# A change to a kernel

A Trainium2 kernel in raw Bass. Each change is traced through the code before it is run; then its result is given, and at the end why.

## The inputs

From the reference program:

~~~python
D_MODEL = 1024
BATCH = 1
SEQ = 512
DEPTH = 2
MLA_HEADS = 4
MLA_Q_LORA = 384
MLA_KV_LORA = 256
MLA_NOPE_DIM = 128
MLA_ROPE_DIM = 64
MLA_V_DIM = 128
MLA_WIDTH = MLA_HEADS * MLA_V_DIM
ROPE_THETA = 10000.0
Q_BLOCK = 128
MLSTM_HEADS = 4
MLSTM_HEAD_DIM = 64
MLSTM_WIDTH = MLSTM_HEADS * MLSTM_HEAD_DIM
MLSTM_CONV = 5
MLSTM_CHUNK = 64
FNET_GROUPS = 4
FNET_GROUP_DIM = 64
FNET_WIDTH = FNET_GROUPS * FNET_GROUP_DIM
MIX_WIDTH = MLA_WIDTH + MLSTM_WIDTH + FNET_WIDTH
IN_SPLITS = (MLA_Q_LORA, MLA_KV_LORA, MLA_ROPE_DIM, MLSTM_WIDTH, MLSTM_WIDTH, MLSTM_WIDTH, 4 * MLSTM_HEADS, FNET_WIDTH)
D_IN = MLA_Q_LORA + MLA_KV_LORA + MLA_ROPE_DIM + 3 * MLSTM_WIDTH + 4 * MLSTM_HEADS + FNET_WIDTH
D_FF = 2816
PLE_DIM = 256
EPS = 1e-6
HEAD_DIM = 64
A_Q_HEADS = 8
A_KV_HEADS = 2
WINDOW = 128
ROPE_DIM = HEAD_DIM // 4
ROPE_THETA_2 = 500000.0
B_HEADS = 4
B_DK = 64
B_DV = 64
C_HEADS = 4
C_DK = 64
C_DV = 64
CONV_WIDTH = 4
CHUNK = 64
C_CONV_CH = C_HEADS * (2 * C_DK + C_DV)
def setup_inputs(seed=0):
    out = dict(first_inputs(seed))
    for name, value in second_inputs(seed + 1).items():
        if name != "x":
            out[name + "_2"] = value
    return out
def setup_inputs(seed=0):
    import zlib
    import numpy as np
    out = dict(_drawn_inputs(seed))
    spreads = {}
    factors = {'ffn1_norm': 4.462,
     'mix_norm': 2.796,
     'mla_q_norm': 8.0,
     'mla_kv_norm': 8.0,
     'mlstm_conv_b': 2.794,
     'mlstm_i_bias': 8.0,
     'mlstm_head_norm': 8.0,
     'mlstm_skip': 8.0,
     'fnet_b': 3.896,
     'ffn2_norm': 5.568,
     'ple_gate_norm': 8.0,
     'ple_post_norm': 4.555,
     'norm_mix_2': 2.685,
     'attn_q_norm_2': 8.0,
     'attn_k_norm_2': 8.0,
     'attn_sinks_2': 200.0,
     'hgrn_out_norm_2': 7.925,
     'gdn_a_log_2': 3.366,
     'gdn_out_norm_2': 7.901,
     'norm_ffn_2': 5.479}
    for name, (base, spread) in spreads.items():
        noise = np.random.default_rng([zlib.crc32(name.encode()), seed]).standard_normal(out[name].shape)
        drawn = base * np.exp(spread * noise) if base else spread * noise
        out[name] = __import__('jax').numpy.asarray(drawn.astype(out[name].dtype))
    for name, factor in factors.items():
        out[name] = (out[name] * factor).astype(out[name].dtype)
    return out
~~~

## The kernel

This version passes the check below. Parts that the changes do not touch are left out, as marked.

~~~python
import math
from contextlib import ExitStack
import numpy as np
import concourse.bass as bass
from concourse import mybir
F32 = mybir.dt.float32
F32R = mybir.dt.float32r
I32 = mybir.dt.int32
ALU = mybir.AluOpType
ACT = mybir.ActivationFunctionType
AX = mybir.AxisListType
P = 128
# ... lines 13 to 19 left out
HD = 64
# ... lines 21 to 26 left out
def constant_columns():
# ... lines 28 to 30 left out
    out = {"ident": np.eye(P, dtype=f), "heads": same64.astype(f)}
# ... lines 32 to 52 left out
    c = np.arange(HD)
    ang = 2 * np.pi * ((c[:, None] * c[None, :]) % HD) / HD
    z = np.zeros((P, P), f)
    dc, ds = z.copy(), z.copy()
    for b in (0, HD):
        dc[b:b + HD, b:b + HD] = np.cos(ang)
        ds[b:b + HD, b:b + HD] = -np.sin(ang)
# ... lines 60 to 65 left out
    pairs_of = np.zeros((36, NORMS + 2, 2, HD), f)
# ... lines 67 to 105 left out
PAR1 = {"ffn1_norm": 8, "mix_norm": 8, "q_norm": 3, "kv_norm": 2, "conv_w": 10, "conv_b": 2, "i_bias": 1,
        "f_bias": 1, "head_norm": 2, "skip": 2, "fnet_b": 2, "ffn2_norm": 8, "gate_norm": 8, "post_norm": 8}
PAR2 = {"norm_mix": 8, "q_norm": 1, "k_norm": 1, "sinks": 8, "hgrn_norm": 1, "conv_w": 24, "a_log": 1,
        "dt_bias": 1, "gdn_norm": 1, "norm_ffn": 8, "ada_b": 48}
# ... lines 110 to 120 left out
def program(nc, t, where, ctx):
    def sb(name, shape, dt=F32):
        return ctx.enter_context(nc.sbuf_tensor(name, shape, dt))
    c1, n1 = columns_of(PAR1)
    c2, n2 = columns_of(PAR2)
# ... lines 126 to 143 left out
    ps = [ctx.enter_context(nc.psum_tensor(f"ps{i}", [P, S], F32)) for i in range(8)]
# ... lines 145 to 147 left out
    SPLIT = 2 * DT * S
    REST = 13064
    SPARE = 1810
    HD_AT, REST_AT = 0, SPLIT
    X_AT = SPLIT + REST
    HL_AT = X_AT + SPLIT
# ... lines 154 to 160 left out
    class Stage:
        last = None
        count = 0
        def __init__(self):
            self.held = ExitStack()
            self.sems = {}
            Stage.count += 1
# ... lines 168 to 194 left out
    class Order:
        def __init__(self, eng, sem):
            self.eng, self.sem, self.count = eng, sem, 0
# ... lines 198 to 204 left out
    class Space:
        def __init__(self, at, size):
            self.at, self.end = at, at + size
        def copy(self):
            return Space(self.at, self.end - self.at)
# ... lines 210 to 219 left out
    def C(name, rows=None, a=0, b=None):
        at, width, r = where[name]
        return cst[0:(rows or r), at + a:at + (width if b is None else b)]
# ... lines 223 to 228 left out
    def col(l, table, name, k=0, rows=P):
        at, width = table[name]
        src = parg if table is cg else par1[:, l, :] if table is c1 else par2[:, l, :]
        return src[0:rows, at + k:at + k + 1]
    def cond(k):
        return col(0, cg, "cond", k)
    def products(bank, lhs, rhs, kt):
        for k in range(kt):
            mm = T.matmul(bank, lhs(k), rhs(k), start=(k == 0), stop=(k == kt - 1))
        return mm
    def split_products(bank, lhs_hi, lhs_lo, rhs_hi, rhs_lo, kt, before=None, first=True, last=True):
# ... lines 240 to 246 left out
    class Split:
        def __init__(self, name, at, kt=DT):
            self.hi = aliased(name + "_hi", [P, kt, S], at)
            self.lo = aliased(name + "_lo", [P, kt, S], at + kt * S)
    class Ring:
        def __init__(self, items):
            self.items = items
            self.hi = aliased("w_hi", [P, HL, CW], HL_AT)
            self.lo = aliased("w_lo", [P, HL, CW], HL_AT + HL * CW)
            self.landed = [ctx.enter_context(nc.semaphore(f"w_landed{b}")) for b in range(RAW)]
            self.high_done, self.low_done, self.used = [ctx.enter_context(nc.semaphore(s)) for s in
                                                        ("w_high_done", "w_low_done", "w_used")]
            self.taken = 0
            self.next_high = self.next_low = 0
            self.limit = 0
# ... lines 262 to 269 left out
        def load(self, sp, n):
            if n >= len(self.items):
                return
            src, size = self.items[n]
# ... lines 274 to 276 left out
            if len(src.shape) == 3:
                dst = dst.rearrange("p (k m) -> p k m", k=src.shape[1])
            sp.dma_start(dst, src).then_inc(self.landed[n % RAW], 16)
# ... lines 280 to 298 left out
        def ready(self, pe, n):
# ... lines 300 to 303 left out
    xs = Split("xs", X_AT)
# ... lines 305 to 319 left out
    def weight_items():
        items = []
        def columns(src, count):
            for j in range(count):
                items.append((src[:, j * CW:(j + 1) * CW], CW))
# ... lines 325 to 332 left out
        def pairs_of(src, l, count):
            for g in range(count // 2):
                columns(src[l, g, :, :], 2)
# ... lines 336 to 355 left out
    class Emit:
        def __init__(self, st, tag, gains, dst):
            self.gains, self.dst = gains, dst
            self.high, self.squares, self.added, self.ready = [st.sem(tag + n) for n in ("_high", "_squares", "_added", "_ready")]
        def act(self, act, k):
            if self.dst:
                A.activation(self.dst.hi[:, k, :], h[:, k, :], ACT.Copy, scale=self.gains[k]).then_inc(self.high, 1)
# ... lines 363 to 365 left out
        def dve(self, dve, k):
            if self.dst:
                dve.wait_ge(self.high, k + 1)
                V.scalar_tensor_tensor(out=self.dst.lo[:, k, :], in0=h[:, k, :], scalar=self.gains[k],
                                       in1=self.dst.hi[:, k, :].bitcast(F32), op0=ALU.mult, op1=ALU.subtract).then_inc(self.ready, 1)
# ... lines 371 to 379 left out
        def tile_wait(self, pe):
            return lambda k: pe.wait_ge(self.ready, k + 1)
        def summed(self, pe):
            pe.wait_ge(self.added, DT)
    class ShiftEmit(Emit):
        def __init__(self, st, tag, gains, shifts, dst, whole):
            super().__init__(st, tag, gains, dst)
            self.shifts, self.whole = shifts, whole
            self.sums, self.rooted, self.scaled = [st.sem(tag + n) for n in ("_sums", "_rooted", "_scaled")]
        def act(self, act, k):
            A.activation(sq[:, k % 2, :], h[:, k, :], ACT.Square).then_inc(self.squares, 1)
            A.activation(self.whole[:, k, :], h[:, k, :], ACT.Copy, scale=self.gains[k])
# ... lines 392 to 395 left out
        def pe(self, pe):
            self.summed(pe)
            T.matmul(ps[6][:, :], ones(P), hsq[:, :], start=True, stop=True).then_inc(self.sums, 1)
# ... lines 399 to 404 left out
        def dve_finish(self, dve):
            dve.wait_ge(self.rooted, 1)
            for k in range(DT + 1):
                if k < DT:
                    V.scalar_tensor_tensor(out=self.whole[:, k, :], in0=root, scalar=self.shifts[k], in1=self.whole[:, k, :],
                                           op0=ALU.mult, op1=ALU.add).then_inc(self.scaled, 1)
                if k >= 1:
                    dve.wait_ge(self.high, k)
                    V.tensor_tensor(self.dst.lo[:, k - 1, :], self.whole[:, k - 1, :], self.dst.hi[:, k - 1, :].bitcast(F32),
                                    ALU.subtract).then_inc(self.ready, 1)
    class Rstd:
        def __init__(self, st, tag, source):
            self.source = source
            self.shifted = isinstance(source, ShiftEmit)
            self.sums, self.rooted, self.inverted = [st.sem(tag + n) for n in ("_sums", "_rooted", "_inverted")]
        def pe(self, pe, consts=None):
            if consts:
                pe.wait_ge(consts, 16)
            if not self.shifted:
                self.source.summed(pe)
                T.matmul(ps[6][:, :], ones(P), hsq[:, :], start=True, stop=True).then_inc(self.sums, 1)
# ... lines 426 to 434 left out
    class Norm:
        def __init__(self, st, name, src, dst, gains, width, space, bank, lhs=None):
            self.src, self.dst, self.gains, self.width = src, dst, gains, width
            self.lhs = ones(P) if lhs is None else lhs
            self.k = len(src)
            self.bank = bank
            self.sq = space.get(2, S)
            self.acc = space.get(S)
            self.root = self.acc if self.k > 1 else self.sq[:, 1, :]
            self.rstd = space.get(S)
# ... lines 445 to 449 left out
            self.ready = st.sem(name + "_ready")
        def square(self, act):
            for k in range(self.k):
                if k >= 2:
                    act.wait_ge(self.added, max(1, k - 2))
                A.activation(self.sq[:, k % 2, :], self.src[k], ACT.Square).then_inc(self.squares, 1)
# ... lines 456 to 462 left out
        def act(self, act):
            self.square(act)
            self.take_root(act)
        def take_root(self, act):
            act.wait_ge(self.summed, 1)
            A.activation(self.root, self.bank, ACT.Sqrt, scale=1.0 / self.width, bias=C("eps")) \
             .then_inc(self.rooted, 1)
        def pe(self, pe):
            if self.k > 1:
                pe.wait_ge(self.added, self.k - 1)
            else:
                pe.wait_ge(self.squares, 1)
            T.matmul(self.bank, self.lhs, self.acc if self.k > 1 else self.sq[:, 0, :], start=True, stop=True) \
             .then_inc(self.summed, 1)
        def dve(self, dve):
            self.add(dve)
            self.invert(dve)
            self.dve_finish(dve)
        def invert(self, dve):
            dve.wait_ge(self.rooted, 1)
            V.reciprocal(self.rstd, self.root).then_inc(self.inverted, 1)
        def dve_finish(self, dve):
            dve.wait_ge(self.inverted, 1)
            for k in range(self.k):
                V.scalar_tensor_tensor(out=self.dst[k], in0=self.src[k], scalar=self.gains[k], in1=self.rstd,
                                       op0=ALU.mult, op1=ALU.mult).then_inc(self.ready, 1)
    class Prepare:
        def __init__(self, st, emit):
            self.emit = emit
            self.landed = [st.sem(f"x_landed{k}") for k in range(DT)]
            self.small = st.sem("small_landed")
            self.wide, self.consts = st.sem("wide_landed"), st.sem("consts_landed")
# ... lines 495 to 521 left out
    class Tables:
        def __init__(self, st, wide):
            self.wide = wide
            self.reduced, self.turned = st.sem("rope_reduced"), st.sem("rope_turned")
            self.bounds_in, self.bounds_out = st.sem("bounds_in"), st.sem("bounds_out")
            self.cond_ready = st.sem("cond_ready")
            self.order = Order(V, st.sem("rope_order"))
# ... lines 529 to 584 left out
    class Adaptive:
        def __init__(self, st, l, half):
            self.l, self.half = l, half
            self.landed, self.scaled, self.added, self.used, self.summed = [
                st.sem(f"a{l}{half}_{n}") for n in ("landed", "scaled", "added", "used", "summed")]
# ... lines 590 to 611 left out
        def pe(self, pe):
            pe.wait_ge(self.added, 2 * NADA)
            for j in range(24):
                mm = T.matmul(ps[7][:, j:j + 1], ada_acc[:, j * P:(j + 1) * P], C("one"), start=True, stop=True)
            mm.then_inc(self.summed, 1)
# ... lines 617 to 619 left out
    class Embed:
        def __init__(self, st, l):
            self.l = l
            self.done, self.copied, self.squares, self.added = [st.sem("e_" + n) for n in ("done", "copied", "squares", "added")]
            self.sums, self.rooted, self.inverted = [st.sem("e_" + n) for n in ("sums", "rooted", "inverted")]
        def pe(self, pe, n):
            ring.ready(pe, n)
            for j in range(DT):
                if j % 4 == 0:
                    ring.ready(pe, n + 1 + j // 4)
                if j >= 2:
                    pe.wait_ge(self.copied, j - 1)
                w_ = lambda part: lambda k: part[:, (n + 1 + j // 4) % HL, k * S + (j % 4) * P:k * S + (j % 4 + 1) * P]
                p_ = ring.tile(ring.hi, n, S), ring.tile(ring.lo, n, S)
                split_products(ps[4 + j % 2][:, :], w_(ring.hi), w_(ring.lo), p_[0], p_[1], 2) \
                    .then_inc(self.done if j < DT - 1 else ring.used, 1 if j < DT - 1 else 3)
# ... lines 636 to 649 left out
        def act_root(self, act):
            act.wait_ge(self.sums, 1)
            A.activation(e_rstd, ps[7][:, :], ACT.Sqrt, scale=1.0 / D, bias=C("eps")).then_inc(self.rooted, 1)
# ... lines 653 to 660 left out
        def dve_invert(self, dve):
            dve.wait_ge(self.rooted, 1)
            V.reciprocal(e_rstd, e_rstd).then_inc(self.inverted, 1)
            dve.wait_ge(self.inverted, 1)
        def dve_scale(self, dve, j):
            V.scalar_tensor_tensor(out=e_at[:, j, :], in0=e_at[:, j, :], scalar=col(self.l, c1, "post_norm", j), in1=e_rstd,
                                   op0=ALU.mult, op1=ALU.mult)
    class FeedForward:
        def __init__(self, st, tag, x, hid, source, emit, scales, adaptive=None, embed=None, tables=None, consts=None, store=False):
            self.x, self.hid, self.source, self.emit, self.scales = x, hid, source, emit, scales
            self.adaptive, self.embed, self.tables, self.consts, self.store = adaptive, embed, tables, consts, store
            self.count = 2 * FT + len(CHUNKS) * DT + (3 if embed else 0)
            self.n0 = ring.take(self.count)
            self.norm = Rstd(st, tag, source)
            self.gate_read, self.silu_ready, self.up_read, self.hid_high, self.hid_ready = [
                st.sem(tag + n) for n in ("_gate_read", "_silu", "_up_read", "_hid_high", "_hid")]
            self.down_read, self.h_updated = st.sem(tag + "_down_read"), st.sem(tag + "_h_updated")
            if store:
                self.stored = st.sem(tag + "_stored")
# ... lines 680 to 689 left out
        def pe(self, pe):
            n = self.n0
            for c, (t0, nt) in enumerate(CHUNKS):
                for j in range(t0, t0 + nt):
                    for a in range(2):
                        ring.ready(pe, n)
# ... lines 696 to 708 left out
                for o in range(DT):
                    if self.adaptive and c == len(CHUNKS) - 1 and o == 4:
                        self.adaptive.pe(pe)
                    ring.ready(pe, n)
# ... lines 713 to 720 left out
        def act(self, act):
            n = self.n0
            for c, (t0, nt) in enumerate(CHUNKS):
                for j in range(t0, t0 + nt):
# ... lines 725 to 739 left out
                    if self.embed and j == E_AFTER + 1:
                        self.embed.act_root(act)
# ... lines 742 to 755 left out
        def dve(self, dve):
            n = self.n0
            for c, (t0, nt) in enumerate(CHUNKS):
                for j in range(t0, t0 + nt):
# ... lines 760 to 781 left out
                    if self.embed and j == E_AFTER + 1:
                        self.embed.dve_invert(dve)
                    if self.embed and E_AFTER + 1 < j < E_AFTER + 6:
                        for i in range(2):
                            self.embed.dve_scale(dve, 2 * (j - E_AFTER - 2) + i)
# ... lines 787 to 792 left out
                    V.scalar_tensor_tensor(out=tmp[:, o % 2, :], in0=ps[4 + o % 2][:, :], scalar=self.scales[o], in1=R[:, :],
                                           op0=ALU.mult, op1=ALU.mult).then_inc(self.down_read, 1)
                    dve.wait_ge(self.down_read, DT * c + o + 1)
                    V.tensor_tensor(h[:, o, :], h[:, o, :], tmp[:, o % 2, :], ALU.add).then_inc(self.h_updated, 1)
                    ring.low(dve, n + HL)
                    if c == len(CHUNKS) - 1 and self.emit:
                        self.emit.dve(dve, o)
                    n += 1
            if self.adaptive:
                self.adaptive.dve(dve)
# ... lines 803 to 830 stand in the diff
            for p in range(2):
# ... lines 832 to 838 stand in the diff
                dve.wait_ge(self.gate_ready, p + 1)
                dve.wait_ge(self.skipped, p + 1)
                V.tensor_tensor(yv[:, 4 + p, :], self.src[:, p, :], self.mo[:, p, :], ALU.mult).then_inc(self.ready, 1)
    class LateDelta(LateHeads):
# ... lines 843 to 856 stand in the diff
        BANKS = (4, 5, 2, 3, 4, 5, 4, 5)
        def __init__(self, st, emit, late, gates=None):
            self.emit, self.gates, self.late = emit, gates, late
            self.n0 = ring.take(DT)
            self.high, self.low, self.h_updated = [st.sem("out_" + n) for n in ("high", "low", "h_updated")]
            self.early = [k for k in range(DT) if k not in late.tiles]
            self.order = self.early + list(late.tiles)
        def sp(self, sp):
            for i in range(DT):
                ring.load(sp, self.n0 + i + RAW)
        def part(self, pe, j, tiles, first, last):
            n = self.n0 + j
            w_hi, w_lo = ring.tile(ring.hi, n), ring.tile(ring.lo, n)
            return split_products(ps[self.BANKS[j]][:, :], lambda i: w_hi(tiles[i]), lambda i: w_lo(tiles[i]),
                                  lambda i: ys.hi[:, tiles[i], :], lambda i: ys.lo[:, tiles[i], :], len(tiles),
# ... lines 872 to 881 stand in the diff
                ring.ready(pe, self.n0 + j)
                pe.wait_ge(self.h_updated, j - 3 if j < 6 else j - 1)
                self.part(pe, j, self.order, True, True).then_inc(ring.used, 1)
            if isinstance(self.emit, ShiftEmit):
                self.emit.pe(pe)
        def act_high(self, act, i):
            A.activation(ys.hi[:, self.order[i], :], yv[:, self.order[i], :], ACT.Copy).then_inc(self.high, 1)
        def act(self, act):
# ... lines 890 to 903 stand in the diff
                act.wait_ge(self.late.ready, i + 1)
                self.act_high(act, 6 + i)
            for j in range(DT):
                ring.high(act, self.n0 + j + HL)
                act.wait_ge(self.h_updated, j + 1)
                self.emit.act(act, j)
            if isinstance(self.emit, ShiftEmit):
                self.emit.act_finish(act)
        def dve_low(self, dve, i):
            k = self.order[i]
            dve.wait_ge(self.high, i + 1)
            V.tensor_tensor(ys.lo[:, k, :], yv[:, k, :], ys.hi[:, k, :].bitcast(F32), ALU.subtract).then_inc(self.low, 1)
        def dve(self, dve):
            self.dve_low(dve, 0)
            ring.low(dve, self.n0)
# ... lines 919 to 928 stand in the diff
            for j in range(DT):
                dve.wait_ge(ring.used, self.n0 + j + 1)
                V.scalar_tensor_tensor(out=h[:, j, :], in0=ps[self.BANKS[j]][:, :], scalar=self.gates[j] if self.gates else 1.0,
                                       in1=h[:, j, :], op0=ALU.mult, op1=ALU.add).then_inc(self.h_updated, 1)
                ring.low(dve, self.n0 + j + HL)
                dve.wait_ge(self.h_updated, j + 1)
                self.emit.dve(dve, j)
            if isinstance(self.emit, ShiftEmit):
                self.emit.dve_finish(dve)
    class GateEmbed:
        def __init__(self, st, x, source, emit, down_read):
            self.x, self.source, self.emit, self.down_read = x, source, emit, down_read
            self.n0 = ring.take(DT)
            self.norm = Rstd(st, "ple", source)
            self.read, self.sig, self.gated, self.h_updated = [st.sem("ple_" + n) for n in ("read", "sig", "gated", "h_updated")]
# ... lines 944 to 946 left out
        def pe(self, pe):
            for j in range(DT):
                n = self.n0 + j
                ring.ready(pe, n)
# ... lines 951 to 988 left out
    class FinalShift(ShiftEmit):
        def __init__(self, st, tag, gains, shifts, dst, whole):
            super().__init__(st, tag, gains, shifts, dst, whole)
            self.weights = st.sem(tag + "_weights")
# ... lines 993 to 1002 left out
        def act(self, act, k):
# ... lines 1004 to 1006 left out
            A.activation(self.whole[:, k, :], h[:, k, :], ACT.Copy, scale=self.gains[k])
# ... lines 1008 to 1011 left out
    class FinalNorm:
        def __init__(self, st):
            self.squares, self.added, self.summed, self.rooted, self.inverted, self.scaled, self.done = [
                st.sem("final" + n) for n in ("_squares", "_added", "_summed", "_rooted", "_inverted", "_scaled", "_done")]
# ... lines 1016 to 1038 left out
        def pe(self, pe, j):
            if j == 8:
                pe.wait_ge(self.added, DT)
                T.matmul(ps[5][:, :], ones(P), hsq[:, :], start=True, stop=True).then_inc(self.summed, 1)
        def pool(self, pool):
            pool.wait_ge(self.inverted, 1)
            for k in range(DT):
                G.tensor_scalar(h[:, k, :], h[:, k, :], col(0, cg, "final_norm", k), None, ALU.mult).then_inc(self.scaled, 1)
# ... lines 1047 to 1052 left out
    def modulation(dve, order):
        for l in range(DEPTH):
            ab = c2["ada_b"][0]
            order.done(V.tensor_tensor(modc[l], ada[:, l, :], par2[:, l, ab:ab + 48], ALU.add))
            for dst, name, at in ((gain_m[l], "norm_mix", 8), (gain_f[l], "norm_ffn", 32)):
                g0 = c2[name][0]
                order.done(V.scalar_tensor_tensor(out=dst, in0=modc[l][:, at:at + 8], scalar=1.0, in1=par2[:, l, g0:g0 + 8],
                                                  op0=ALU.add, op1=ALU.mult))
    class Project:
        def __init__(self, st, x, source, count, width):
            self.x, self.source, self.count, self.width = x, source, count, width
            self.n0 = ring.take(count + 4)
            self.norm = Rstd(st, "in", source)
            self.copied, self.row_sums, self.row_rooted, self.rows_inverted = [
                st.sem("in_" + n) for n in ("copied", "row_sums", "row_rooted", "rows_inverted")]
            self.spread = st.sem("in_spread")
        def pe(self, pe):
            for j in range(self.count):
                n = self.n0 + j
                ring.ready(pe, n)
# ... lines 1073 to 1086 left out
            for i in range(4):
                n = self.n0 + self.count + i
                ring.ready(pe, n)
# ... lines 1090 to 1108 left out
        def act_rows(self, act, parts):
            act.wait_ge(self.rows_inverted, 1)
            act.wait_ge(ring.used, self.n0 + self.count + 4)
            for j in range(2):
                for dst, src in parts(j):
                    A.activation(dst, src, ACT.Copy, scale=rowsum[:, 1, j:j + 1])
        def dve_finish(self, dve, parts):
            dve.wait_ge(self.rows_inverted, 1)
            dve.wait_ge(ring.used, self.n0 + self.count + 4)
            for j in range(2, 4):
                for dst, src in parts(j):
                    V.tensor_scalar(dst, src, rowsum[:, 1, j:j + 1], None, ALU.mult)
    class Project1(Project):
        def __init__(self, st, l, m, x, source, space):
            super().__init__(st, x, source, 11, S)
            cq, ckv = m[1], m[2]
            self.nq = Norm(st, "nq", [cq[:, k, :] for k in range(3)], [cq[:, k, :] for k in range(3)],
                           [col(l, c1, "q_norm", k) for k in range(3)], 384, space, ps[6][:, :])
            self.nk = Norm(st, "nk", [ckv[:, k, :] for k in range(2)], [ckv[:, k, :] for k in range(2)],
                           [col(l, c1, "kv_norm", k) for k in range(2)], 256, space, ps[7][:, :])
# ... lines 1129 to 1151 left out
        def act(self, act):
            y, cq, ckv, kr, mx, mo, gi, gf, vz, uq, ukv = self.m
            for j in range(self.count + 4):
# ... lines 1155 to 1159 left out
                if j == 4:
                    act.wait_ge(self.copied, 3)
                    self.nq.square(act)
                if j == 6:
                    act.wait_ge(self.copied, 5)
                    self.nk.square(act)
                if j == 8:
                    self.nq.take_root(act)
                    self.nk.take_root(act)
            act.wait_ge(self.spread, 1)
            for rows_, bias, r in ((gi, "i_bias", 0), (gf, "f_bias", 64)):
                A.activation(rows_[0:32, :], kr_tmp[r:r + 32, :], ACT.Identity, bias=col(self.l, c1, bias)[0:32, :])
                A.activation(rows_[32:36, :], kr_tmp[r + 32:r + 36, ::-1], ACT.Identity, bias=col(self.l, c1, bias)[32:36, :])
            self.act_rows(act, self.parts)
        def dve(self, dve):
# ... lines 1175 to 1177 left out
            for j in range(self.count):
                if j == 0:
# ... lines 1180 to 1182 left out
                    for i in range(2):
                        V.memset(vz[:, :, 3 * HD * i + HD:3 * HD * i + 2 * HD], 1.0)
# ... lines 1185 to 1195 left out
                if j == 9:
                    self.nq.invert(dve)
                    self.nq.dve_finish(dve)
                if j == 10:
                    self.nk.invert(dve)
                    self.nk.dve_finish(dve)
            for j in range(self.count, self.count + 4):
                ring.low(dve, self.n0 + j + HL)
            self.dve_finish(dve, self.parts)
    def mixer1_buffers():
        m = Space(REST_AT, REST)
# ... lines 1207 to 1213 left out
        a, b = Space(REST_AT, maps - REST_AT), Space(maps, m.end - 2 * S - maps)
# ... lines 1215 to 1217 left out
    def work_space():
        return Space(HD_AT + DT * S, SPLIT - DT * S), Space(X_AT, WORDS - X_AT)
# ... lines 1220 to 1233 left out
    def mixer1_attention(l, m, work):
# ... lines 1235 to 1246 left out
        with Stage() as st:
# ... lines 1248 to 1313 left out
            def _(act):
                for j in range(14):
# ... lines 1316 to 1323 left out
                    if j == 5:
                        for c in range(2):
                            act.wait_ge(conv_ready, c + 1)
                            A.activation(xc[:, c, :], conv[:, c, :], ACT.Silu, bias=col(l, c1, "conv_b", c)).then_inc(xc_ready, 1)
# ... lines 1328 to 1331 left out
                for j in range(4):
                    act.wait_ge(done, 15 + j)
                    A.activation(qk[:, j // 2, j % 2, :], ps[(14 + j) % 4][:, :], ACT.Copy, scale=HD ** -0.5 if j < 2 else 1.0) \
# ... lines 1335 to 1350 left out
            def _(dve):
# ... lines 1352 to 1354 left out
                for c in range(2):
                    w_ = lambda k: col(l, c1, "conv_w", 5 * c + k)
# ... lines 1357 to 1372 left out
                for m, (dst, src) in enumerate(((rows_a, a), (rows_m, F), (rows_t, M))):
                    if m == 2:
                        dve.wait_ge(gate_out, 3)
                    V.tensor_copy(dst[0:32, :], src[0:32, :]).then_inc(zeroed, 1)
                    dve.wait_ge(zeroed, m + 1)
                    V.tensor_copy(dst[32:36, :], src[32:36, ::-1]).then_inc(rows_ready, 1)
# ... lines 1379 to 1401 left out
    def mixer1_mlstm(l, m, work, spectrum):
# ... lines 1403 to 1410 left out
        hsum = sp_.get(2, S)
# ... lines 1412 to 1420 left out
        with Stage() as st:
# ... lines 1422 to 1449 left out
            def fourier_copy(act, j):
# ... lines 1451 to 1453 left out
                else:
                    ins = A.activation(y[:, j, :], ps[4][:, :], ACT.Identity, bias=col(l, c1, "fnet_b", j - 6))
# ... lines 1456 to 1472 left out
            def _(pe):
# ... lines 1474 to 1477 left out
                for s_, (g, j) in enumerate(steps):
# ... lines 1479 to 1509 left out
                    at = 3 * HD * p + HD * e
                    T.matmul(sums(q, e)[:, r], vz[:, j, at:at + P], wgt[:, s_ % 4, r], start=(k == 0), stop=(k == ST - 1)) \
                     .then_inc(used, 1)
            def evacuate(act, q, e):
# ... lines 1514 to 1516 left out
                top, bottom = slice(0, HD), slice(HD, P)
# ... lines 1518 to 1553 left out
            def invert(dve, q, cols):
                V.reciprocal(dens[q % 2][:, cols], dens[q % 2][:, cols]).then_inc(inverted, 1)
            @st.block.vector
            def _(dve):
                order = Order(dve, st.sem("dve_order"))
                for s_ in range(len(steps) + 1):
# ... lines 1560 to 1581 left out
                    if 1 <= q < NP and 3 <= i <= 6:
                        invert(dve, q - 1, slice((i - 3) * PIECE, (i - 2) * PIECE))
                q = NP - 1
                bound(dve, order, q)
                invert(dve, q, slice(0, S))
# ... lines 1587 to 1589 left out
                V.tensor_tensor(hsum[:, 1, :], hsum[:, 1, :], nums[q % 2], ALU.add)
            @st.block.gpsimd
            def _(pool):
                order = Order(pool, st.sem("pool_order"))
                for s_, (g, j) in enumerate(steps):
# ... lines 1595 to 1599 left out
                    if q and i == 2 * ST - 1:
# ... lines 1601 to 1603 left out
                        if d == 0:
                            G.tensor_tensor(hsum[:, p, :], nums[q % 2], dens[q % 2], ALU.mult).then_inc(dir_ready, 1)
                        else:
                            order.done(G.tensor_tensor(nums[q % 2], nums[q % 2], dens[q % 2], ALU.mult))
                            pool.wait_ge(dir_ready, q)
                            G.tensor_tensor(hsum[:, p, :], hsum[:, p, :], nums[q % 2], ALU.add).then_inc(dir_ready, 1)
        return hsum, xc, mo
    def mixer2_buffers():
        m = Space(REST_AT, REST)
# ... lines 1613 to 1624 left out
    low = Space(HD_AT + DT * S, SPLIT - DT * S)
    cv, taps = low.get(6, S), low.get(2, S)
    early = Space(HD_AT, DT * S)
    head_sq, head_root, head_rstd, rope_tmp = early.get(5, S), early.get(S), early.get(S), early.get(S)
    spare = Space(SPARE_AT, SPARE)
# ... lines 1630 to 1637 left out
    class HeadNorms:
        def __init__(self, st, tag, x, gains, width, space=None, bank=ps[6]):
            self.x, self.gains, self.width, self.n, self.bank = x, gains, width, len(x), bank
            self.sq, self.root, self.rstd = ((space.get(2, S), space.get(S), space.get(S)) if space
                                             else (head_sq, head_root, head_rstd))
            self.rows = slice(0, 2 * self.n)
            self.squares, self.summed, self.rooted, self.inverted, self.spread, self.ready = [
                st.sem(tag + name) for name in ("_squares", "_summed", "_rooted", "_inverted", "_spread", "_ready")]
        def act_square(self, act, r):
            A.activation(self.sq[:, r, :], self.x[r], ACT.Square).then_inc(self.squares, 1)
        def pe_sums(self, pe):
            for r in range(self.n):
                pe.wait_ge(self.squares, r + 1)
                mm = T.matmul(self.bank[self.rows, :], C("heads_in", P, 2 * NORMS * r, 2 * NORMS * r + 2 * self.n), self.sq[:, r, :],
                              start=(r == 0), stop=(r == self.n - 1))
            mm.then_inc(self.summed, 1)
        def act_root(self, act):
            act.wait_ge(self.summed, 1)
            A.activation(self.root[self.rows, :], self.bank[self.rows, :], ACT.Sqrt, scale=1.0 / self.width,
                         bias=C("eps")[self.rows, :]).then_inc(self.rooted, 1)
        def dve_invert(self, dve, cols=slice(0, S)):
            dve.wait_ge(self.rooted, 1)
            V.reciprocal(self.rstd[self.rows, cols], self.root[self.rows, cols]).then_inc(self.inverted, 1)
        def pe_spread(self, pe, r, bank, pieces=1):
            pe.wait_ge(self.inverted, pieces)
            T.matmul(ps[bank][:, :], pick_pair(2 * self.n, r), self.rstd[self.rows, :], start=True, stop=True) \
             .then_inc(self.spread, 1)
        def dve_scale(self, dve, r, bank):
            dve.wait_ge(self.spread, r + 1)
            V.scalar_tensor_tensor(out=self.x[r], in0=self.x[r], scalar=self.gains[r], in1=ps[bank][:, :],
                                   op0=ALU.mult, op1=ALU.mult).then_inc(self.ready, 1)
    class Project2(Project):
        def __init__(self, st, l, x, source, final=None):
            super().__init__(st, x, source, 20, 384)
# ... lines 1672 to 1683 left out
            self.l2 = HeadNorms(st, "l2", [cv[:, c, :] for c in range(4)], [HD ** -0.5 if c < 2 else 1.0 for c in range(4)], 1.0)
            self.xr = [aq[:, j, :] for j in range(4)] + [ak[:, P:P + S]]
            self.win = HeadNorms(st, "win", self.xr, [col(l, c2, "q_norm" if r < 4 else "k_norm") for r in range(5)], HD)
# ... lines 1687 to 1689 left out
        def pool(self, pool):
            order = Order(pool, self.conv_order)
            for c in range(4, 6):
                w_ = lambda k: col(self.l, c2, "conv_w", 4 * c + k)
# ... lines 1694 to 1702 left out
        def pe_after(self, pe, j):
            if self.final:
                self.final.pe(pe, j)
            if j == 9:
                self.l2.pe_sums(pe)
# ... lines 1708 to 1717 left out
            if j == 12:
                pe.wait_ge(self.eg_ready, 2)
                pe.wait_ge(self.cols_ready, 1)
                for r in range(4):
                    self.l2.pe_spread(pe, r, 4 + r)
            if j == 13:
                pe.wait_ge(self.l2.ready, 3)
                self.win.pe_sums(pe)
            if j == 15:
                pe.wait_ge(self.l2.ready, 4)
                for r in range(4):
                    self.win.pe_spread(pe, r, 4 + r)
            if j == 16:
                pe.wait_ge(self.win.ready, 1)
                self.win.pe_spread(pe, 4, 4)
                for r in range(3):
                    pe.wait_ge(self.win.ready, r + 2 if r < 2 else 4)
                    T.matmul(ps[5 + r][:, :], C("rot_win"), self.xr[r], start=True, stop=True).then_inc(self.turned, 1)
            if j == 17:
                pe.wait_ge(self.rotated, 1)
                T.matmul(ps[5][:, :], C("rot_win"), self.xr[3], start=True, stop=True).then_inc(self.turned, 1)
                pe.wait_ge(self.win.ready, 5)
# ... lines 1740 to 1742 left out
        def act_after(self, act, j):
# ... lines 1744 to 1749 left out
            if j == 7:
                act.wait_ge(self.copied, 7)
                A.activation(rowc[R4, :], rowc[R4, :], ACT.Sigmoid).then_inc(self.g_out, 1)
                A.activation(nega[R4, 0:1], col(l, c2, "a_log", 0, 4), ACT.Exp).then_inc(self.g_out, 1)
                A.activation(rowg[R4, :], rowg[R4, :], ACT.Identity, bias=col(l, c2, "dt_bias", 0, 4)).then_inc(self.g_out, 1)
            if j == 8:
# ... lines 1756 to 1760 left out
                for r in range(4):
                    self.l2.act_square(act, r)
            if j == 10:
                act.wait_ge(self.rows_ready, 1)
                self.l2.act_root(act)
# ... lines 1766 to 1774 left out
            if j == 12:
                act.wait_ge(self.copied, 12)
                act.wait_ge(self.l2.summed, 1)
                for r in range(5):
                    self.win.act_square(act, r)
            if j == 13:
                act.wait_ge(self.l2.inverted, 1)
                self.win.act_root(act)
# ... lines 1783 to 1793 left out
        def dve_after(self, dve, j):
# ... lines 1795 to 1801 left out
            if j < 4:
                w_ = lambda k: col(self.l, c2, "conv_w", 4 * j + k)
# ... lines 1804 to 1823 left out
            if j == 11:
                self.l2.dve_invert(dve)
                dve.wait_ge(self.cols_ready, 3)
                order.done(V.tensor_tensor(ecol[:, :, 8:12], ecol[:, :, 0:4], dcols[:, :, 0:4], ALU.mult))
            if j == 12:
                for r in range(4):
                    self.l2.dve_scale(dve, r, 4 + r)
            if j == 13:
                dve.wait_ge(self.l2.ready, 4)
# ... lines 1833 to 1838 left out
            if j == 14:
                self.win.dve_invert(dve)
            if j == 15:
                for r in range(4):
                    self.win.dve_scale(dve, r, 4 + r)
            if j == 16:
                self.win.dve_scale(dve, 4, 4)
# ... lines 1846 to 1878 left out
        def dve(self, dve):
# ... lines 1880 to 1900 left out
            self.dve_finish(dve, self.parts)
# ... lines 1902 to 1911 left out
    def mixer2(l):
        B_AT = X_AT
        b_space = Space(X_AT, 2 * SPLIT)
# ... lines 1915 to 1918 left out
        ytop = Space(HD_AT + 4 * S, 4 * S)
# ... lines 1920 to 1932 left out
        state = flat(kb)[:, 0:2 * HD].rearrange("p (a c) -> p a c", c=HD)
        vnew = flat(kb)[:, 2 * HD:6 * HD].rearrange("p (a c) -> p a c", c=HD)
# ... lines 1935 to 1939 left out
        sk = c2["sinks"][0]
# ... lines 1941 to 1943 left out
        def headcols(i):
            return ecol[:, :, 4 * i:4 * i + 4].unsqueeze(3).to_broadcast([P, ST, H, HD])
        hv = lambda a: a.rearrange("p j (e c) -> p j e c", c=HD)
        with Stage() as st:
# ... lines 1948 to 1957 left out
            hg_norm = HeadNorms(st, "hg", [hg[:, c, :] for c in range(2)], [col(l, c2, "hgrn_norm")] * 2, HD,
                                Space(REST_AT, 4 * S), ps[2])
# ... lines 1960 to 1971 left out
            def window_pe(pe):
                for m in range(11):
# ... lines 1974 to 1994 left out
                    if m >= 3:
# ... lines 1996 to 2001 left out
                        for q in range(ST):
                            for a in range(0 if q else 1, 2):
                                mm = T.matmul(ps[3][b:b + 64, q * P:(q + 1) * P], vn[:, q - 1 + a, f * HD:(f + 1) * HD],
# ... lines 2005 to 2036 left out
            def window_dve(dve):
                order = order_a
                for m in range(11):
                    if m < 8:
# ... lines 2041 to 2043 left out
                        for a in range(2):
                            mask = C("window").rearrange("p (q k) -> p q k", q=2) if a == 0 else \
                                C("window", None, 256, 512).unsqueeze(1).to_broadcast([P, 2, 2 * P])
                            V.scalar_tensor_tensor(out=sc[m % 3][:, 2 * a:2 * a + 2, :],
                                                   in0=ps[a][:, :].rearrange("p (q k) -> p q k", q=2),
                                                   scalar=HD ** -0.5, in1=mask, op0=ALU.mult, op1=ALU.add).then_inc(masked, 1)
# ... lines 2050 to 2062 left out
            def hgrn_pe(pe):
# ... lines 2064 to 2109 left out
                for hd in range(H):
                    c, e = divmod(hd, 2)
                    out = ps[c][64 * e:64 * e + 64, :]
                    v_ = lambda j: vn[:, j, P + hd * HD:P + (hd + 1) * HD]
# ... lines 2114 to 2124 left out
                hg_norm.pe_sums(pe)
# ... lines 2126 to 2128 left out
                for c in range(2):
                    hg_norm.pe_spread(pe, c, 2 + c, 2)
                yield
            def hgrn_act(act):
# ... lines 2133 to 2155 left out
                for c in range(2):
                    hg_norm.act_square(act, c)
                yield
                hg_norm.act_root(act)
# ... lines 2160 to 2162 left out
            def hgrn_dve(dve):
# ... lines 2164 to 2223 left out
                hg_norm.dve_invert(dve, slice(0, S // 2))
                yield
                hg_norm.dve_invert(dve, slice(S // 2, S))
                yield
                for c in range(2):
                    hg_norm.dve_scale(dve, c, 2 + c)
                for c in range(2):
                    dve.wait_ge(hg_gate, c + 1)
                    dve.wait_ge(hg_norm.ready, c + 1)
                    V.tensor_tensor(yv[:, 4 + c, :], hg[:, c, :], bg[:, c, :], ALU.mult)
                yield
            def delta_pe(pe):
# ... lines 2236 to 2306 left out
                for j in range(ST):
                    for hd in range(H):
                        mm = T.matmul(ps[4 + j // 2][:, (j % 2) * 256 + hd * HD:(j % 2) * 256 + (hd + 1) * HD], Tt[:, hd, j, :],
                                      vN[:, j, hd * HD:(hd + 1) * HD], start=True, stop=True)
                mm.then_inc(u_done, 1)
                for hd in range(H):
                    for j in range(ST):
                        mm = T.matmul(ps[6 + hd // 2][64 * (hd % 2):64 * (hd % 2) + 64, j * P:(j + 1) * P],
                                      kN[:, j, hd * HD:(hd + 1) * HD], Tt[:, hd, j, :], start=True, stop=True)
# ... lines 2316 to 2320 left out
                for j in range(ST):
# ... lines 2322 to 2324 left out
                    for hd in range(H):
                        r = heads_of[hd % 2]
                        mm = T.matmul(ps[5 - hd % 2][:, (hd // 2) * HD:(hd // 2 + 1) * HD], WT[r, hd // 2, q], state[r, hd // 2, :],
# ... lines 2328 to 2338 left out
                    for hd in range(H):
                        mm = T.matmul(ps[6][heads_of[hd % 2], (hd // 2) * HD:(hd // 2 + 1) * HD], kdec[:, j, hd * HD:(hd + 1) * HD],
# ... lines 2341 to 2387 left out
            def delta_dve(dve):
# ... lines 2389 to 2393 left out
                V.tensor_tensor(hv(vN), hv(vN), dcols[:, :, 0:4].unsqueeze(3).to_broadcast([P, ST, H, HD]), ALU.mult) \
# ... lines 2395 to 2433 left out
                for j in range(ST):
# ... lines 2435 to 2438 left out
                    for e in range(2):
                        V.tensor_tensor(vnew.rearrange("p (a e) c -> p a e c", e=2)[:, :, e, :],
                                        U[:, j, :].rearrange("p (a e c) -> p a e c", e=2, c=HD)[:, :, e, :],
# ... lines 2442 to 2445 left out
                    for c in range(2):
                        V.scalar_tensor_tensor(out=state[:, c, :], in0=state[:, c, :], scalar=eGB[:, c, (j + 1) * P - 1:(j + 1) * P],
                                               in1=ps[6][:, c * HD:(c + 1) * HD], op0=ALU.mult, op1=ALU.add).then_inc(s_ready, 1)
# ... lines 2449 to 2753 left out
~~~

## The check

Each version is built for the chip and then run in the instruction-level simulator with its race detector on. The run must end, and the outputs must be finite and agree with the reference within bounds. A version can fail by a data race, a semaphore race, a deadlock, NaN or inf, wrong values, a read of memory that it has not written, or a refusal by the build. The simulator fills memory that was never written with NaN and refuses most reads of bytes that still belong to an earlier tile.

## Change 1, to the kernel above

~~~diff
--- before.py
+++ after.py
@@ -803,28 +803,30 @@
             if isinstance(self.emit, ShiftEmit):
                 self.emit.dve_finish(dve)
     class LateHeads:
-        def __init__(self, st, src, gains, spaces):
+        def __init__(self, st, src, gains, space):
             self.src = src
-            self.norms = [Norm(st, f"late{c}", [src[:, c, :]], [src[:, c, :]], [gains[c]], HD, spaces[c], ps[c][:, :], lhs=C("heads"))
-                          for c in range(2)]
+            self.norms = HeadNorms(st, "late", [src[:, c, :] for c in range(2)], gains, HD, space, ps[0])
             self.gate_ready, self.ready = st.sem("late_gate"), st.sem("late_ready")
-        def pe(self, pe):
-            for x in self.norms:
-                x.pe(pe)
+        def pe_sums(self, pe):
+            self.norms.pe_sums(pe)
+        def pe_spread(self, pe):
+            for c in range(2):
+                self.norms.pe_spread(pe, c, c)
         def act_squares(self, act):
-            for x in self.norms:
-                x.square(act)
+            for c in range(2):
+                self.norms.act_square(act, c)
         def act_roots(self, act):
-            for x in self.norms:
-                x.take_root(act)
-        def dve_normalise(self, dve, c):
-            self.norms[c].invert(dve)
-            self.norms[c].dve_finish(dve)
+            self.norms.act_root(act)
+        def dve_invert(self, dve):
+            self.norms.dve_invert(dve)
+        def dve_scale(self, dve):
+            for c in range(2):
+                self.norms.dve_scale(dve, c, c)
     class LateMlstm(LateHeads):
         def __init__(self, st, l, parts):
             hsum, self.xc, self.mo = parts
             self.tiles = (4, 5)
-            super().__init__(st, hsum, [col(l, c1, "head_norm", p) for p in range(2)], [Space(X_AT, 2048), Space(X_AT + 2048, 2048)])
+            super().__init__(st, hsum, [col(l, c1, "head_norm", p) for p in range(2)], Space(X_AT, 2048))
             self.skips = [col(l, c1, "skip", p) for p in range(2)]
             self.skipped = st.sem("late_skipped")
         def act_gate(self, act):
@@ -832,7 +834,7 @@
                 A.activation(self.mo[:, p, :], self.mo[:, p, :], ACT.Sigmoid).then_inc(self.gate_ready, 1)
         def dve_output(self, dve):
             for p in range(2):
-                dve.wait_ge(self.norms[p].ready, 1)
+                dve.wait_ge(self.norms.ready, p + 1)
                 V.scalar_tensor_tensor(out=self.src[:, p, :], in0=self.xc[:, p, :], scalar=self.skips[p], in1=self.src[:, p, :],
                                        op0=ALU.mult, op1=ALU.add).then_inc(self.skipped, 1)
             for p in range(2):
@@ -843,14 +845,14 @@
         def __init__(self, st, l, parts):
             o, self.gate = parts
             self.tiles = (6, 7)
-            super().__init__(st, o, [col(l, c2, "gdn_norm")] * 2, [Space(X_AT + 3072, 2048), Space(X_AT + 5120, 2048)])
+            super().__init__(st, o, [col(l, c2, "gdn_norm")] * 2, Space(X_AT + 3072, 2048))
         def act_gate(self, act):
             for c in range(2):
                 A.activation(self.gate[:, c, :], self.gate[:, c, :], ACT.Silu).then_inc(self.gate_ready, 1)
         def dve_output(self, dve):
             for c in range(2):
                 dve.wait_ge(self.gate_ready, c + 1)
-                dve.wait_ge(self.norms[c].ready, 1)
+                dve.wait_ge(self.norms.ready, c + 1)
                 V.tensor_tensor(yv[:, 6 + c, :], self.src[:, c, :], self.gate[:, c, :], ALU.mult).then_inc(self.ready, 1)
     class ProjectOut:
         AHEAD = 4
@@ -872,10 +874,12 @@
                                   (lambda i: pe.wait_ge(self.low, self.order.index(tiles[i]) + 1)) if j == 0 else None,
                                   first=first, last=last)
         def pe(self, pe):
-            self.late.pe(pe)
+            self.late.pe_sums(pe)
             for j in range(self.AHEAD):
                 ring.ready(pe, self.n0 + j)
                 self.part(pe, j, self.early, True, False)
+                if j == 1:
+                    self.late.pe_spread(pe)
             for j in range(self.AHEAD):
                 self.part(pe, j, self.late.tiles, False, True).then_inc(ring.used, 1)
             for j in range(self.AHEAD, DT):
@@ -890,14 +894,13 @@
             self.late.act_squares(act)
             self.act_high(act, 0)
             ring.high(act, self.n0)
-            self.act_high(act, 1)
-            self.late.act_roots(act)
-            for i in range(2, 6):
+            for i in range(1, 6):
                 self.act_high(act, i)
             ring.high(act, self.n0 + 1)
-            self.late.act_gate(act)
+            self.late.act_roots(act)
             ring.high(act, self.n0 + 2)
             ring.high(act, self.n0 + 3)
+            self.late.act_gate(act)
             if isinstance(self.emit, ShiftEmit):
                 A.activation(junk[:, :], C("one"), ACT.Sqrt)
             for i in range(2):
@@ -919,10 +922,10 @@
             for i in range(1, 6):
                 self.dve_low(dve, i)
             ring.low(dve, self.n0 + 1)
-            self.late.dve_normalise(dve, 0)
+            self.late.dve_invert(dve)
             ring.low(dve, self.n0 + 2)
-            self.late.dve_normalise(dve, 1)
             ring.low(dve, self.n0 + 3)
+            self.late.dve_scale(dve)
             self.late.dve_output(dve)
             for i in (6, 7):
                 self.dve_low(dve, i)
~~~

### Trace

1. The diff, in order.
- `LateHeads.__init__`: two `Norm` objects, tagged `late0` and `late1`, become one `HeadNorms` tagged `"late"`, with one space and bank `ps[0]`.
- Methods: `pe` splits into `pe_sums` and `pe_spread` (banks 0 and 1). `dve_normalise` splits into `dve_invert` and `dve_scale`.
- `LateMlstm`: `Space(X_AT, 2048)`. `dve_output` waits `self.norms.ready` at `p + 1`.
- `LateDelta`: `Space(X_AT + 3072, 2048)`, with the same change of wait.
- `ProjectOut.pe`: sums first, spread after part 1.
- `ProjectOut.act`: the roots move after `ring.high(act, self.n0 + 1)`, and the gate moves after `n0 + 3`.
- `ProjectOut.dve`: invert after `ring.low` of `n0 + 1`, scale after `n0 + 3`.

2. Space. `HeadNorms` takes `space.get(2, S), space.get(S), space.get(S)` = 1024 + 512 + 512 = 2048 words, exactly the size given. For mLSTM: `sq` X_AT+0..1023, `root` +1024..1535, `rstd` +1536..2047. The old `Norm` with k = 1 put `root` in `self.sq[:, 1, :]` and left `acc` untouched, so +1024..1535 (and +4096..4607 for delta) is newly written. Those words were inside the old spaces. Where `hsum` and `o` lie is in left-out lines, so nothing is concluded against them.

3. Shapes. n = 2 gives `rows = slice(0, 4)`. `pe_sums` uses `heads_in` columns 2·NORMS·r to 2·NORMS·r+4, so lhs is [128, 4] and the output is `ps[0][0:4, :]`. r = 0 starts and r = 1 stops the group. The root reads `ps[0][0:4]`, `rstd[0:4]` is inverted, and `pick_pair(4, r)` spreads it to 128 partitions. `hg_norm` has the same n = 2 and the same width HD, so the constants cover this shape. `x` and `gains` both have two entries. The operands are PSUM and SBUF on PE, ACT and DVE, which the engine table of the Trainium skill's "PSUM — Partial Sum Buffer" allows.

4. Banks. Is `ps[0]` overwritten by the spread while ACT still reads the sums? `pe_spread` waits `self.inverted` at 1. DVE inverts after `rooted`, and `rooted` is incremented by the ACT instruction that read `ps[0]`. The order is closed by `pe.wait_ge(self.inverted, pieces)`. `ps[1]` is written only by the second spread. The parts use `BANKS = (4, 5, 2, 3, ...)`, so the open groups in 4 and 5 are not touched. `dve_scale` waits `spread` at 1, then 2, before reading banks 0 and 1.

5. Does the new order deadlock? ACT squares twice, and PE meets `squares` 1 and 2, then raises `summed`. ACT does high 0, `ring.high` n0, highs 1 to 5, `ring.high` n0+1, then waits `summed`, which is already coming. DVE does low 0 to 5 and `ring.low` n0 and n0+1, then waits `rooted`. PE part 0 needs `low` 1 to 6 and part 1 needs item n0+1, both issued before DVE's invert. Then `inverted` releases the spread. DVE goes on with `ring.low` for n0+2 and n0+3, whose highs ACT issues after the root without needing the spread. Then DVE scales. PE parts 2 and 3 need those lows only. No cycle shows in the printed lines. The ring's own waits are left out.

6. Emission into the same words. If the emit destination overlaps `rstd`, ACT writes it only after `h_updated`. That follows the late parts, the late lows and `dve_scale`, which waited `spread`. PE's read of `rstd` is therefore complete. `root` was read by DVE earlier on that chain, and `sq` was consumed before `summed`.

7. Semaphore names. `HeadNorms` creates `st.sem(tag + name)` for `"_squares"`, `"_summed"`, `"_rooted"`, `"_inverted"`, `"_spread"`, `"_ready"`. With tag `"late"` the last is `"late_ready"`. The next line of `LateHeads` is `self.gate_ready, self.ready = st.sem("late_gate"), st.sem("late_ready")`. The same stage is asked twice for one name. The old tags gave `late0_ready` and `late1_ready`, which do not meet `late_ready`. Does one name give one semaphore? `Stage` holds `self.sems = {}`, a dictionary, but the body of `sem` is left out. A dictionary fits a lookup by name or a record by name; which one is not printed.

8. Counts if the two names are one semaphore.
- `dve_scale` r = 0 raises it to 1 and r = 1 to 2.
- `LateMlstm.dve_output` waits 1 and 2, both met. The two `skipped` increments follow, and the final writes `V.tensor_tensor(yv[:, 4 + p, :], ...)` raise it to 3 and 4.
- ACT runs `act.wait_ge(self.late.ready, i + 1)` for i = 0, 1, meaning "yv tile written". These need 1 and 2, which the scales already gave.
- `act_high(act, 6 + i)` then reads `yv[:, self.order[6 + i], :]`, that is tile 4 or 5, while DVE has not yet written it.

9. Does anything else order that read? Before it ACT has issued its own gates and the `ring.high` calls. The gate is waited on by DVE, not the reverse. `low` and `h_updated` are not waited on by ACT before `act_high`. So the DVE write of `yv` and the ACT read would be unordered. `LateDelta` is the same: the scales give 1 and 2, while `yv[:, 6 + c, :]` is written at 3 and 4.

10. Could the shared semaphore be reported as a semaphore race instead? All four increments are DVE instructions issued in order, so no two engines compete for the count. The defect is the uncovered read. If `sem` instead makes a fresh semaphore per call, the counts are separate (2 for the norm, 2 for the output) and step 8 does not occur. If it refuses repeats, the build stops.

11. Same-engine dependency. `dve_scale` c = 1 writes `x[1]`, and `dve_output` waits `norms.ready` at 2 before reading it. For p = 0 it waits 1. This is closed by `dve.wait_ge(self.norms.ready, p + 1)` in either reading.

12. Weighing. Space, banks, shapes and queue order close in the printed lines. The one open fault is the collision on `late_ready` between `HeadNorms.ready` and `LateHeads.ready`. With a store keyed by name, ACT's wait is met one stage too early and it reads `yv` unordered with DVE's write, first met in the mLSTM output projection. The left-out body of `sem` keeps a pass, or a build refusal, possible. The forecast is a data race on `yv`.

Verdict before the run: it fails with a data race (chance of passing: 37 in 100).

### Result

The version read memory that it had not written, or went out of bounds.

~~~text
RuntimeError: Attempt to read data for sbuf tensor arena_49 (id: 22) accessed memory that's potentially conflicting with
  - hd_hi_50 (line 160, 
~~~

## Trying a fix

Steps 7 to 9 found this fault. The message, cut after `hd_hi_50`, names a read through `arena_49`; likely that is `yv` tile 4, still holding `hd_hi` bytes when `act_high(act, 6)` runs early. The norm needs its own `_ready` name; renaming its tag covers both subclasses.

~~~diff
--- before.py
+++ after.py
@@ -806,5 +806,5 @@
         def __init__(self, st, src, gains, space):
             self.src = src
-            self.norms = HeadNorms(st, "late", [src[:, c, :] for c in range(2)], gains, HD, space, ps[0])
+            self.norms = HeadNorms(st, "late_norm", [src[:, c, :] for c in range(2)], gains, HD, space, ps[0])
             self.gate_ready, self.ready = st.sem("late_gate"), st.sem("late_ready")
         def pe_sums(self, pe):
~~~

With separate names the two scales raise only `late_norm_ready`, so ACT's waits at 1 and 2 on `late_ready` count the final writes of `yv`. The other five names of the norm move with the tag and meet no printed name. No word of space changes. What remains is a second fault in the left-out lines: the newly written root words could overlap `hsum` or `o`, or the constants could differ. The printed counts and order close, so a pass is likely. Chance of passing: 87 in 100.

The patched version passed the check.

The pass confirms the cure: with the norm's semaphore on its own name, ACT is released by the final writes of `yv`. It does not show which instruction the message meant, and the patched version was not run on a chip. The patch adds no wait and gives up no overlap or part of the change. Renaming `"late_ready"` in `LateHeads.__init__` would mend the same place.

## Why change 1 failed

The deciding rule is the check's own: most reads of bytes that still belong to an earlier tile are refused. The wait arithmetic comes from the code. Before the change, the separate tags of the two norms protected these waits.

On a chip the early wait is real too: the engines synchronize only through semaphores, so ACT could put stale data in `ys.hi`. `ys.lo` is the later `yv` minus `ys.hi`, so part of the error may cancel; the size was not measured.

The trace in hindsight. Steps 7 to 9 reached the cause; step 12 went wrong with "The forecast is a data race on `yv`". It took the unordered pair as the first report, without asking whose bytes ACT would find there. The printed `ytop = Space(HD_AT + 4 * S, 4 * S)` and `HD_AT, REST_AT = 0, SPLIT` point to space likely shared with the earlier `hd` split, and the check states that most such reads are refused.

Step 7 left sharing open. `self.sems = {}` and the tag-prefixed names pointed to it, and the pass of the patched version, which changes only the tag, bears it out. The message does not name the stage. The space, bank and queue counts in steps 2 to 6 agree with the printed lines. The trace named no second fault, and the run showed none.

To carry over. When a change swaps in a helper that builds semaphore names from a tag, write out every full name against the others of that stage and recount each wait. If a consumer is then released before the first write, check which earlier tile holds those bytes.
